# A change to a kernel

A Trainium2 kernel in Tile for eight cores. Each change is traced through the code before it is run; then its result is given, and at the end why.

## The inputs

From the reference program:

~~~python
D_MODEL = 1024
BATCH = 1
SEQ = 256
DEPTH = 1
CHUNK = 64
EPS = 1e-6
GLA_HEADS = 4
GLA_DK = 64
GLA_DV = 128
GLA_GATE_RANK = 16
GLA_GATE_TAU = 16.0
GLA_GATE_BIAS_INIT = 2.0
ATT_HEADS = 8
ATT_DH = 64
N_BACK_CHUNKS = 8
BAND_CHUNKS = N_BACK_CHUNKS + 1
REL_CLIP = 256
MASK_VALUE = -1e30
N_EXPERTS = 32
TOP_K = 4
D_FF = D_MODEL
SWIGLU_ALPHA = 1.702
SWIGLU_LIMIT = 7.0
MOE_BLOCK = 256
GLA_QK_W = GLA_HEADS * GLA_DK
GLA_V_W = GLA_HEADS * GLA_DV
ATT_W = ATT_HEADS * ATT_DH
MIX_W = GLA_V_W + ATT_W
IN_SIZES = (GLA_QK_W, GLA_QK_W, GLA_V_W, GLA_GATE_RANK, GLA_V_W, ATT_W, ATT_W, ATT_W)
IN_W = sum(IN_SIZES)
IN_SPLITS = [int(s) for s in np.cumsum(IN_SIZES)[:-1]]
kernel_name = "hybrid_gla_bandattn_moe_block"
_drawn_inputs = setup_float32
def setup_float32(seed: int = 0) -> dict:
    key = jax.random.key(0)
    ks = jax.random.split(key, 17)
    f32 = jnp.float32
    L, D = DEPTH, D_MODEL
    nrm = lambda k, shape, s: jax.random.normal(k, shape, f32) * s
    return {
        "x": nrm(ks[0], (BATCH, SEQ, D), 1.0),
        "norm1_g": 1.0 + nrm(ks[1], (L, D), 0.02),
        "w_in": nrm(ks[2], (L, D, IN_W), D ** -0.5),
        "gla_gate_up": nrm(ks[3], (L, GLA_GATE_RANK, GLA_QK_W), GLA_GATE_RANK ** -0.5),
        "gla_gate_bias": GLA_GATE_BIAS_INIT + nrm(ks[4], (L, GLA_QK_W), 0.1),
        "gla_norm_g": 1.0 + nrm(ks[5], (L, GLA_DV), 0.02),
        "q_norm_g": 1.0 + nrm(ks[6], (L, ATT_DH), 0.02),
        "k_norm_g": 1.0 + nrm(ks[7], (L, ATT_DH), 0.02),
        "rel_bias": nrm(ks[8], (L, ATT_HEADS, 2 * REL_CLIP + 1), 0.3),
        "w_out": nrm(ks[9], (L, MIX_W, D), MIX_W ** -0.5),
        "norm2_g": 1.0 + nrm(ks[10], (L, D), 0.02),
        "router_w": nrm(ks[11], (L, D, N_EXPERTS), D ** -0.5),
        "router_b": nrm(ks[12], (L, N_EXPERTS), 0.01),
        "moe_w_in": nrm(ks[13], (L, N_EXPERTS, D, 2 * D_FF), D ** -0.5),
        "moe_b_in": nrm(ks[14], (L, N_EXPERTS, 2 * D_FF), 0.01),
        "moe_w_out": nrm(ks[15], (L, N_EXPERTS, D_FF, D), D_FF ** -0.5),
        "moe_b_out": nrm(ks[16], (L, N_EXPERTS, D), 0.01),
    }
def setup_float32(seed=0):
    import zlib
    import numpy as np
    out = dict(_drawn_inputs(seed))
    spreads = {}
    factors = {'q_norm_g': 3.012,
     'k_norm_g': 8.0,
     'moe_b_in': 8.0,
     'moe_b_out': 8.0,
     'gla_norm_g': 2.912,
     'router_b': 2.815}
    for name, (base, spread) in spreads.items():
        noise = np.random.default_rng([zlib.crc32(name.encode()), seed]).standard_normal(out[name].shape)
        drawn = base * np.exp(spread * noise) if base else spread * noise
        out[name] = __import__('jax').numpy.asarray(drawn.astype(out[name].dtype))
    for name, factor in factors.items():
        out[name] = (out[name] * factor).astype(out[name].dtype)
    return out
def setup_inputs():
    return {k: jnp.asarray(v).astype(jnp.bfloat16) for k, v in setup_float32(0).items()}
~~~

## The kernel

This version passes the check below.

~~~python
import contextlib
from concourse import mybir
import concourse.bass as bass
from concourse.libnrt import PhysicalAddress, get_dma_mask_from_physical, logical_to_physical_core_id
CORES = ("core_a", "core_b", "hbm")
BF = mybir.dt.bfloat16
FP = mybir.dt.float16
F32 = mybir.dt.float32
ACT = mybir.ActivationFunctionType
ALU = mybir.AluOpType
AX = mybir.AxisListType
GROUPS = [list(range(8))]
EPS = 1e-6
NE = 4
CAP = 56
SL = 64
RING = 15
WARM = 13
AHEAD = 4
def input_shard_spec():
    return {
        "rel_bias": (None, CORES, None),
        "moe_w_in": (None, CORES, None, None),
        "moe_w_out": (None, CORES, None, None),
        "moe_b_in": (None, CORES, None),
    }
def kernel(tc, ins, outs):
    nc = tc.nc
    V, S, G, T = nc.vector, nc.scalar, nc.gpsimd, nc.tensor
    out = outs[0]
    x = ins["x"][0]
    w_in = ins["w_in"][0]
    w_out = ins["w_out"][0]
    with contextlib.ExitStack() as es, tc.sbuf_pool(name="sb", bufs=1) as sb, tc.sbuf_pool(name="wr", bufs=RING) as wr, \
            tc.psum_pool(name="pp", bufs=8) as pp:
        def st(shape, dt, name, tag=None):
            return sb.tile(shape, dt, name=name, tag=tag or name)
        def ps(shape=(128, 512), dt=F32, name="ps"):
            return pp.tile(list(shape), dt, name=name, tag="ps")
        MA = st([128, 8, 256], FP, "MA")
        XA = st([128, 8, 256], FP, "XA")
        rf = st([128, 8, 256], FP, "rf")
        OA = st([128, 8, 256], FP, "OA")
        PIECES = [(256 * i, 128) for i in range(4)]
        YA = st([128, 4, 8, 128], FP, "YA")
        Yp = [YA[:, i] for i in range(4)]
        YX = YA[:, 0:2].rearrange("p a r f -> p (a r f)").rearrange("p (r f) -> p r f", r=8)
        bufs = [MA, XA, rf, OA] + Yp
        cc = es.enter_context(tc.collective(replica_groups=GROUPS, shared_outs=[b[:] for b in bufs], sems=len(bufs) + 4))
        recv = {id(b): s for b, s in zip(bufs, cc.sems)}
        def exchange(dst, src, sem=None, local=None, **pattern):
            sem = sem or recv[id(dst)]
            inc = cc.remote_dma_broadcast_einops(dst[:], src, remote_sem=sem, local_sem=local, **pattern)
            cc.wait_inc(sem, inc, acquire=[dst[:]])
        def allgather(dst, src):
            exchange(dst, src, repeat="R p f -> S p R f")
        eps = st([128, 1], F32, "eps")
        G.memset(eps[:], EPS)
        kd = st([128, 2, 2, 64], FP, "kd")
        G.memset(kd[:], 0.0)
        wz = st([128, 640], FP, "wz", "sg3")
        G.memset(wz[:], 0.0)
        def sel(dst, src, pattern, base, cm, op, fill):
            G.affine_select(out=dst, in_=src, compare_op=op, fill=fill, base=base, pattern=pattern, channel_multiplier=cm)
        idf = st([128, 128], F32, "idf")
        G.memset(idf[:], 0.0)
        sel(idf[:], idf[:], [[-1, 128]], 0, 1, ALU.not_equal, 1.0)
        idb = st([128, 128], BF, "idb")
        V.tensor_copy(idb[:], idf[:])
        idh = st([128, 128], FP, "idh")
        idh_done = V.tensor_copy(idh[:], idf[:])
        pw = ps()
        for i in range(WARM):
            T.matmul(pw[:], wz[:, 0:128], wz[:, 128:640], start=True, stop=True)
        gr = st([16, 128], BF, "gr")
        xn = st([128, 2, 1024], BF, "xn", "A")
        for t in range(2):
            S.dma_start(out=xn[:, t, :], in_=x[128 * t:128 * t + 128, :])
        S.dma_start(out=gr[0:8, :], in_=ins["norm1_g"][0].rearrange("(k p) -> k p", p=128))
        S.dma_start(out=gr[8:16, :], in_=ins["norm2_g"][0].rearrange("(k p) -> k p", p=128))
        W = st([128, 8, 416], BF, "W", "W")
        wv = w_in.rearrange("(k p) n -> p k n", p=128)
        nc.sync.dma_start(out=W[:, :, 0:16], in_=wv[:, :, 1024:1040])
        pid = nc.sync.partition_id()
        nc.sync.dma_start(out=W[:, :, 16:416], in_=wv[:, :, bass.ds(pid * 384, 400)])
        ht = st([128, 2, 128], BF, "ht")
        gqk = st([128, 1], BF, "gqk")
        src = ins["rel_bias"][0, 0][129:129 + 128]
        with nc.allow_non_contiguous_dma(reason="small per-partition parameters"):
            nc.sync.dma_start(out=ht[:].rearrange("p a b -> p (a b)"), in_=bass.AP(tensor=src.tensor, offset=src.offset, ap=[[1, 128], [1, 256]]))
        gn = st([64, 1], BF, "gn")
        up = st([32, 64], BF, "up")
        rw = st([128, 8, 32], BF, "rw")
        rbb = st([128, 32], BF, "rbb")
        bi = st([128, 128], BF, "bi")
        bo = st([32, 128], BF, "bo")
        pidg = nc.gpsimd.partition_id()
        halfg = pidg // 2
        with nc.allow_non_contiguous_dma(reason="small per-partition parameters"):
            G.dma_start(out=up[0:16, :], in_=ins["gla_gate_up"][0][:, bass.ds(halfg * 64, 64)])
            G.dma_start(out=up[16:17, :], in_=ins["gla_gate_bias"][0][bass.ds(halfg * 64, 64)].rearrange("(o f) -> o f", o=1))
            G.dma_start(out=gqk[0:64, :], in_=ins["q_norm_g"][0].rearrange("(p o) -> p o", o=1))
            G.dma_start(out=gqk[64:128, :], in_=ins["k_norm_g"][0].rearrange("(p o) -> p o", o=1))
            G.dma_start(out=gn[:], in_=ins["gla_norm_g"][0][bass.ds((pidg % 2) * 64, 64)].rearrange("(p o) -> p o", o=1))
        wo = st([128, 1024], BF, "wo")
        for h in range(2):
            nc.sync.dma_start(out=wo[64 * h:64 * h + 64, :], in_=w_out[bass.ds(pid * 64 + 512 * h, 64), :])
        wi_d = ins["moe_w_in"][0].rearrange("e (k p) n -> e p k n", p=128)
        wo_d = ins["moe_w_out"][0].rearrange("e (k p) n -> e p k n", p=128)
        chunks = {}
        last = []
        def after(inst, prev, reason="order"):
            tc.add_manual_dep(inst.ins, prev.ins.name,
                              mybir.DependencyInfo(mybir.DependencyClass.Sync, mybir.DependencyReason.DATA), reason=reason)
        def pace(inst, ahead=AHEAD):
            if len(last) >= ahead:
                after(inst, last[-ahead], "bounded weight prefetch")
            last.append(inst)
        HALVES = slice(0, 4), slice(4, 8)
        def load_in(e, c):
            w = wr.tile([128, 2, 8, 256], BF, name="w", tag="w")
            for h in range(2):
                for ks in HALVES:
                    pace(nc.sync.dma_start(out=w[:, h, ks], in_=wi_d[e][:, ks, 1024 * h + 256 * c:1024 * h + 256 * c + 256]))
            chunks[("i", e, c)] = w
        def load_out(e, h):
            w = wr.tile([128, 2, 8, 256], BF, name="w", tag="w")
            chunks[("o", e, h)] = w
            if (e, h) == (NE - 1, 1):
                return
            for q in range(2):
                for ks in HALVES:
                    pace(nc.sync.dma_start(out=w[:, q, ks], in_=wo_d[e][:, ks, 512 * h + 256 * q:512 * h + 256 * q + 256]))
        order = []
        for e in range(NE):
            order += [(load_in, e, c) for c in range(4)] + [(load_out, e, h) for h in range(2)]
        for f, e, c in order[:RING]:
            f(e, c)
        nc.scalar.preload_act_table_set("natural_log_exp_and_others")
        def rsqrt(dst, src, scale=1.0):
            S.activation(dst, src, ACT.Ln, bias=eps[0:dst.shape[0], :], scale=scale)
            S.activation(dst, dst, ACT.Exp, scale=-0.5)
        junk = st([128, 2048], BF, "junk", "E")
        ss = st([128, 2], F32, "ss")
        rr = st([128, 2], F32, "rr")
        xs = st([128, 2, 1024], FP, "xs", "B")
        xT = st([128, 2, 8, 128], FP, "xT", "C")
        S.activation(junk[:, 0:1024], xn[:, 0, :], ACT.Square, accum_out=ss[:, 0:1])
        sq1 = V.scalar_tensor_tensor(out=junk[:, 1024:2048], in0=xn[:, 1, :], scalar=1.0, in1=xn[:, 1, :], op0=ALU.mult, op1=ALU.mult,
                                     accum_out=ss[:, 1:2])
        after(sq1, idh_done)
        for t in range(2):
            rsqrt(rr[:, t:t + 1], ss[:, t:t + 1], 1.0 / 1024)
            xs_done = V.tensor_scalar(out=xs[:, t, :], in0=xn[:, t, :], scalar1=rr[:, t:t + 1], scalar2=None, op0=ALU.mult)
            after(xs_done, sq1)
        p = ps((128, 16), BF)
        T.transpose(p[:], gr[:], idb[0:16, 0:16])
        g12 = st([128, 16], F32, "g12")
        after(V.tensor_copy(g12[:], p[:]), xs_done)
        g1, g2f = g12[:, 0:8], g12[:, 8:16]
        for t in range(2):
            for hk in range(2):
                p = ps((128, 4, 128), FP)
                for k in range(4):
                    inst = T.transpose(p[:, k, :], xs[:, t, (4 * hk + k) * 128:(4 * hk + k + 1) * 128], idh[:])
                if (t, hk) == (0, 1):
                    for k in range(4, 8):
                        S.activation(xT[:, 0, k, :], p[:, k - 4, :], ACT.Copy, scale=g1[:, k:k + 1])
                    continue
                xT_done = V.tensor_tensor(out=xT[:, t, 4 * hk:4 * hk + 4, :], in0=p[:],
                                in1=g1[:, 4 * hk:4 * hk + 4].unsqueeze(2).to_broadcast([128, 4, 128]), op=ALU.mult)
        xsl = st([128, 2, 128], BF, "xsl")
        pv = nc.vector.partition_id()
        jx = st([128, 128], BF, "jx")
        G.memset(jx[:], 0.0)
        sel(jx[:], jx[:], [[1, 128]], -127, 1, ALU.not_equal, 1.0)
        um = st([128, 128], F32, "um")
        G.memset(um[:], 1.0)
        sel(um[:], um[:], [[-1, 128]], 0, 1, ALU.is_gt, 0.0)
        ind = st([128, 2], F32, "ind")
        bd = st([128, 128], BF, "bd")
        m128 = st([128, 64], BF, "m128")
        mcol = st([128, 1], BF, "mcol")
        tri = st([128, 128], BF, "tri")
        G.memset(tri[:], 1.0)
        sel(tri[:], tri[:], [[1, 128]], 0, -1, ALU.is_gt, 0.0)
        ones = st([128, 128], BF, "ones")
        mrow = st([128, 128], BF, "mrow")
        mneg = st([128, 64], BF, "mneg")
        io = st([128, SL], F32, "io")
        G.iota(io[:], pattern=[[1, SL]], base=0, channel_multiplier=0, allow_small_or_imprecise_dtypes=True)
        G.memset(io[:, CAP:SL], -1.0)
        with nc.allow_non_contiguous_dma(reason="small per-partition parameters"):
            G.dma_start(out=rw[:], in_=ins["router_w"][0].rearrange("(k p) e -> p k e", p=128))
            rsrc = ins["router_b"][0]
            G.dma_start(out=rbb[:], in_=bass.AP(tensor=rsrc.tensor, offset=rsrc.offset, ap=[[0, 128], [1, 32]]))
        G.memset(bi[:], 0.0)
        G.dma_start(out=bi[0:16 * NE, :], in_=ins["moe_b_in"][0].rearrange("e (m f) -> (e m) f", f=128))
        with nc.allow_non_contiguous_dma(reason="one column block of every expert"):
            G.dma_start(out=bo[:], in_=ins["moe_b_out"][0][:, bass.ds(pidg * 128, 128)])
        for i in range(3):
            prev, inst = inst, T.matmul(pw[:], wz[:, 0:128], wz[:, 128:640], start=True, stop=True)
            after(inst, prev)
        gqf = st([128, 1], F32, "gqf")
        gnf = st([64, 1], F32, "gnf")
        UNITS = []
        for h in range(4):
            UNITS.append(("gq", (2 * h, 2 * h + 1)))
        for h in range(4):
            UNITS.append(("gk", (2 * h, 2 * h + 1)))
        for h in range(4):
            UNITS += [("v0", (2 * h, 2 * h + 1)), ("v1", (2 * h, 2 * h + 1))]
        for kind in ("og", "q", "k", "v"):
            UNITS += [(kind, (d,)) for d in range(8)]
        def place(kind, d):
            if kind in ("v0", "v1"):
                return (2, 1) if int(kind[1]) == d % 2 else (3, 0)
            return {"q": (0, 0), "k": (0, 1), "og": (1, 0), "gq": (1, 1), "gk": (2, 0), "v": (3, 1)}[kind]
        pe = nc.tensor.partition_id()
        skip = [((pe + 5) // 8) * 16, ((pe + 6) // 8) * 16]
        pb = []
        for j in range(3):
            p = ps((128, 256))
            for k in range(8):
                T.matmul(p[:], W[:, k, bass.ds(skip[j == 2] + 16 + 128 * j, 128)], xT[:, :, k, :], start=(k == 0), stop=(k == 7))
            pb.append(p)
        UB = [st([128, 256], FP, f"UB{j}") for j in range(3)]
        V.tensor_copy(UB[0][:], pb[0][:])
        S.copy(UB[1][:], pb[1][:])
        ub_done = V.tensor_copy(UB[2][:], pb[2][:])
        after(V.memset(um[64:128, 0:64], 0.0), ub_done)
        after(V.memset(ind[:], 0.0), ub_done)
        after(V.memset(ind[0:64, 0:1], 1.0), ub_done)
        after(V.memset(ind[64:128, 1:2], 1.0), ub_done)
        after(V.memset(bd[:], 0.0), ub_done)
        after(V.memset(bd[0:64, 0:64], 1.0 / 64), ub_done)
        after(V.memset(bd[64:128, 64:128], 1.0 / 64), ub_done)
        after(V.memset(m128[:], 1.0 / 128), ub_done)
        after(V.memset(mcol[:], 1.0 / 1024), ub_done)
        after(V.memset(ones[:], 1.0), ub_done)
        after(V.memset(mrow[:], 0.0), ub_done)
        after(V.memset(mrow[0:1, 0:64], 1.0), ub_done)
        after(V.memset(mneg[:], -1e30), ub_done)
        for inst in (V.tensor_scalar(out=gqf[0:64, :], in0=gqk[0:64, :], scalar1=0.125, scalar2=None, op0=ALU.mult),
                     V.tensor_copy(gqf[64:128, :], gqk[64:128, :]), V.tensor_copy(gnf[:], gn[:])):
            after(inst, ub_done)
        after(V.tensor_copy(xsl[:], xn[:, :, bass.ds(pv * 128, 128)]), ub_done)
        un = XA[:, 0:4, :]
        got = cc.sems[len(bufs) + 2]
        root_of = lambda arm, rank: logical_to_physical_core_id(arm.logical - arm.logical % 8 + rank, arm.node_id_4)
        engines = lambda a, b: get_dma_mask_from_physical(a, b)
        for arm in tc.SwitchCoreId([mybir.EngineType.Pool]):
            rank = arm.logical % 8
            for i in range(6):
                kind, dests = UNITS[6 * rank + i]
                for d in dests:
                    core = root_of(arm, d)
                    to = PhysicalAddress.from_phys(core, node_id=arm.node_id_4)
                    slot, h = place(kind, d)
                    cc.remote_dma(XA[64 * h:64 * h + 64, slot, :], UB[i // 2][64 * (i % 2):64 * (i % 2) + 64, :], remote_sem=got,
                                  pid=to.pnc, routing_id=to.rid, dma_engine_mask=engines(arm.pa.phys, core))
            total = sum(bin(engines(root_of(arm, u // 6), root_of(arm, rank))).count("1")
                        for u, (kind, dests) in enumerate(UNITS) if rank in dests)
            cc.wait_inc(got, total, acquire=[XA[:]])
        def projT(c0, m):
            p = ps((m, 256))
            for k in range(8):
                T.matmul(p[:], W[:, k, c0:c0 + m], xT[:, :, k, :], start=(k == 0), stop=(k == 7))
            return p
        lrT = st([32, 256], FP, "lrT")
        V.memset(lrT[:], 1.0)
        p = projT(0, 16)
        V.tensor_copy(lrT[0:16, :], p[:])
        pz = ps((128, 2, 64))
        for t in range(2):
            T.matmul(pz[:, t, :], lrT[0:17, 128 * t:128 * t + 128], up[0:17, :], start=True, stop=True)
        z = st([128, 2, 64], F32, "z")
        na = st([128, 2, 64], F32, "na")
        V.tensor_copy(z[:], pz[:])
        V.scalar_tensor_tensor(out=na[:], in0=z[:], scalar=-1.0, in1=z[:], op0=ALU.mult, op1=ALU.min)
        S.activation(na[:], na[:], ACT.Exp)
        S.activation(na[:], na[:], ACT.Ln, bias=1.0)
        z_done = V.scalar_tensor_tensor(out=z[:], in0=z[:], scalar=0.0, in1=na[:], op0=ALU.min, op1=ALU.subtract)
        pc = ps((128, 2, 64))
        pt = ps((64, 4))
        for t in range(2):
            T.matmul(pc[:, t, :], um[:], z[:, t, :], start=True, stop=True)
            T.matmul(pt[:, 2 * t:2 * t + 2], z[:, t, :], ind[:], start=True, stop=True)
        ed = st([128, 2, 64], F32, "ed")
        S.activation(ed[:], pc[:], ACT.Exp, scale=1.0 / 16)
        dec = st([64, 4], F32, "dec")
        dec_done = S.activation(dec[:], pt[:], ACT.Exp, scale=1.0 / 16)
        pqk, pogq = un[:, 0, :], un[:, 1, :]
        sqb = st([128, 256], BF, "sqb")
        after(S.activation(sqb[:], pqk[:], ACT.Square), dec_done)
        pc_ = ps((128, 2, 256), FP)
        for t in range(2):
            for i in range(2):
                T.transpose(pc_[:, t, 128 * i:128 * i + 128], un[:, 2 + i, 128 * t:128 * t + 128], idh[:])
        for c in range(2):
            r = slice(64 * c, 64 * c + 64)
            V.tensor_tensor(out=kd[r, :, c, :], in0=pc_[r, :, 0:64], in1=ed[r, :, :], op=ALU.mult)
        vv = st([128, 2, 192], FP, "vv")
        V.tensor_copy(vv[:], pc_[:, :, 64:256])
        pms = ps((128, 256))
        T.matmul(pms[:], bd[:], sqb[:], start=True, stop=True)
        rq = st([128, 256], F32, "rq")
        rsqrt(rq[:], pms[:])
        pu = ps((64, 4, 128))
        for t in range(2):
            for c in range(2):
                T.matmul(pu[:, 2 * t + c, :], kd[:, t, c, :], vv[:, t, 0:128], start=True, stop=True)
        sf = st([64, 4, 128], FP, "sf")
        V.tensor_copy(sf[:, 0, :], pu[:, 0, :])
        for n in range(1, 4):
            V.scalar_tensor_tensor(out=sf[:, n, :], in0=sf[:, n - 1, :], scalar=dec[:, n:n + 1], in1=pu[:, n, :],
                                   op0=ALU.mult, op1=ALU.add)
        qT = st([64, 256], FP, "qT")
        kT = st([64, 256], FP, "kT")
        V.scalar_tensor_tensor(out=qT[:], in0=pqk[0:64, :], scalar=gqf[0:64, :], in1=rq[0:64, :], op0=ALU.mult, op1=ALU.mult)
        V.scalar_tensor_tensor(out=kT[:], in0=pqk[64:128, :], scalar=gqf[64:128, :], in1=rq[64:128, :], op0=ALU.mult, op1=ALU.mult)
        pr = [None, None]
        sm = st([128, 2], F32, "sm")
        nm = st([128, 2], F32, "nm")
        for t in range(2):
            p = ps((128, 256))
            w = 128 * (t + 1)
            for kt in range(t + 1):
                T.matmul(p[:, 128 * kt:128 * kt + 128], ht[:, t - kt, :], jx[:], start=(kt == 0), stop=False)
            T.matmul(p[:, w - 64:w], mrow[:], mneg[:], start=False, stop=False)
            T.matmul(p[:, 0:w], qT[:, 128 * t:128 * t + 128], kT[:, 0:w], start=False, stop=True)
            V.tensor_reduce(out=nm[:, t:t + 1], in_=p[:, 0:w], axis=AX.X, op=ALU.max, negate=True)
            pe = st([128, w], FP, f"pe{t}")
            S.activation(pe[:], p[:, 0:w], ACT.Exp, bias=nm[:, t:t + 1], accum_out=sm[:, t:t + 1])
            pr[t] = pe
        gqT = st([64, 256], FP, "gqT")
        after(S.activation(gqT[:], pogq[64:128, :], ACT.Copy, scale=0.125), dec_done)
        sg = st([64, 256], F32, "sg")
        after(V.tensor_scalar(out=sg[:], in0=pogq[0:64, :], scalar1=-1.0, scalar2=40.0, op0=ALU.mult, op1=ALU.min), z_done)
        S.activation(sg[:], sg[:], ACT.Exp)
        S.activation(sg[:], sg[:], ACT.Ln, bias=1.0)
        S.activation(sg[:], sg[:], ACT.Exp, scale=-1.0)
        V.scalar_tensor_tensor(out=sg[:], in0=pogq[0:64, :], scalar=gnf[:], in1=sg[:], op0=ALU.mult, op1=ALU.mult)
        po = ps((128, 256))
        for n in range(4):
            T.matmul(po[:, 64 * n:64 * n + 64], sf[:, n, :], gqT[:, 64 * n:64 * n + 64], start=True, stop=True)
        V.reciprocal(sm[:], sm[:])
        p = ps((128, 3, 128), FP)
        for t in range(2):
            V.tensor_scalar(out=pr[t][:], in0=pr[t][:], scalar1=sm[:, t:t + 1], scalar2=None, op0=ALU.mult)
            for kt in range(t + 1):
                T.transpose(p[:, t + kt, :], pr[t][:, 128 * kt:128 * kt + 128], idh[:])
        pT = st([128, 3, 128], FP, "pT")
        V.tensor_copy(pT[:], p[:])
        mixT = st([128, 256], FP, "mixT")
        p = ps((128, 256))
        T.matmul(p[64:128, 0:128], vv[:, 0, 128:192], pT[:, 0, :], start=True, stop=True)
        T.matmul(p[64:128, 128:256], vv[:, 0, 128:192], pT[:, 1, :], start=True, stop=False)
        T.matmul(p[64:128, 128:256], vv[:, 1, 128:192], pT[:, 2, :], start=False, stop=True)
        S.copy(mixT[64:128, :], p[64:128, :])
        sqo = st([128, 256], BF, "sqo")
        S.activation(sqo[:], po[:], ACT.Square)
        pss = ps((64, 256))
        T.matmul(pss[:], m128[:], sqo[:], start=True, stop=True)
        t1 = st([64, 256], F32, "t1")
        V.tensor_tensor(out=t1[:], in0=po[0:64, :], in1=sg[:], op=ALU.mult)
        rg = st([64, 256], F32, "rg")
        rsqrt(rg[:], pss[:])
        V.tensor_tensor(out=mixT[0:64, :], in0=t1[:], in1=rg[:], op=ALU.mult)
        pm = st([128, 8, 256], FP, "pm", "E")
        for i in range(4):
            p = ps((128, 2, 256))
            for j in range(2):
                T.matmul(p[:, j, :], wo[:, 128 * (2 * i + j):128 * (2 * i + j) + 128], mixT[:], start=True, stop=True)
            if i % 2:
                S.copy(pm[:, 2 * i:2 * i + 2, :], p[:])
            else:
                pm_done = V.tensor_copy(pm[:, 2 * i:2 * i + 2, :], p[:])
        exchange(MA, pm[:], rearrange="R p S f -> S p R f")
        p = ps((128, 128), BF)
        T.transpose(p[:], bi[:], idb[:])
        bT = st([128, 4, 2, 8], F32, "bT")
        pbv = p[:, 0:64].rearrange("p (e h m) -> p e h m", e=NE, h=2)
        V.tensor_copy(bT[:, :, 0, :], pbv[:, :, 0, :])
        V.tensor_scalar(out=bT[:, :, 1, :], in0=pbv[:, :, 1, :], scalar1=1.0, scalar2=None, op0=ALU.add)
        zeroed = [V.memset(b[:], 0.0) for b in (YA, OA)]
        for inst in zeroed:
            after(inst, pm_done)
        px = ps((128, 256))
        for t in range(2):
            T.matmul(px[:, 128 * t:128 * t + 128], xsl[:, t, :], idb[:], start=(t == 0), stop=False)
        for r in range(8):
            T.matmul(px[:], idh[:], MA[:, r, :], start=False, stop=(r == 7))
        x1h = st([128, 256], FP, "x1h")
        x1h_done = V.tensor_copy(x1h[:], px[:])
        for inst in zeroed:
            after(x1h_done, inst)
        x1f = st([128, 256], F32, "x1f")
        S.copy(x1f[:], px[:])
        allgather(XA, x1h[:])
        x1n = st([128, 2, 128], F32, "x1n")
        p = ps((128, 2, 128))
        for t in range(2):
            T.transpose(p[:, t, :], x1f[:, 128 * t:128 * t + 128], idf[:])
        V.tensor_copy(x1n[:], p[:])
        grw = st([128, 8, 32], FP, "grw")
        late_grw = V.tensor_tensor(out=grw[:], in0=rw[:], in1=g2f[:].unsqueeze(2).to_broadcast([128, 8, 32]), op=ALU.mult)
        after(late_grw, x1h_done)
        sqx = st([128, 8, 256], BF, "sqx", "E")
        S.activation(sqx[:, 0:4, :], XA[:, 0:4, :], ACT.Square)
        V.tensor_tensor(out=sqx[:, 4:8, :], in0=XA[:, 4:8, :], in1=XA[:, 4:8, :], op=ALU.mult)
        plg = ps((128, 2, 32))
        psq = ps((128, 2))
        for t in range(2):
            for k in range(8):
                T.matmul(plg[:, t, :], XA[:, k, 128 * t:128 * t + 128], grw[:, k, :], start=(k == 0), stop=(k == 7))
        for t in range(2):
            for k in range(8):
                T.matmul(psq[:, t:t + 1], sqx[:, k, 128 * t:128 * t + 128], mcol[:], start=(k == 0), stop=(k == 7))
        r2 = st([128, 2], F32, "r2")
        rsqrt(r2[:], psq[:])
        lg = st([128, 2, 32], F32, "lg")
        m8 = st([128, 2, 8], F32, "m8")
        mk = st([128, 2, 32], BF, "mk")
        nm0 = st([128, 2], F32, "nm0")
        gt = st([128, 2, 32], F32, "gt")
        for t in range(2):
            V.scalar_tensor_tensor(out=lg[:, t, :], in0=plg[:, t, :], scalar=r2[:, t:t + 1], in1=rbb[:], op0=ALU.mult, op1=ALU.add)
            V.max(out=m8[:, t, :], in_=lg[:, t, :])
            V.tensor_scalar(out=mk[:, t, :], in0=lg[:, t, :], scalar1=m8[:, t, 3:4], scalar2=None, op0=ALU.is_ge)
        V.tensor_scalar(out=nm0[:], in0=m8[:, :, 0], scalar1=-1.0, scalar2=None, op0=ALU.mult)
        pp_ = ps((128, 2, 32))
        T.matmul(pp_[:, 0, :], tri[:], mk[:, 0, :], start=True, stop=True)
        T.matmul(pp_[:, 1, :], ones[:], mk[:, 0, :], start=True, stop=False)
        T.matmul(pp_[:, 1, :], tri[:], mk[:, 1, :], start=False, stop=True)
        pos = st([128, 2, 32], F32, "pos")
        V.tensor_scalar(out=pos[:], in0=mk[:], scalar1=-1024.0, scalar2=1024.0, op0=ALU.mult, op1=ALU.add)
        V.tensor_tensor(out=pos[:], in0=pos[:], in1=pp_[:], op=ALU.add)
        NS = NE * SL
        pos4 = st([128, 2, NE], F32, "pos4")
        V.tensor_copy(pos4[:], pos[:, :, bass.ds(pv * NE, NE)])
        se = st([128, 2, NE, SL], FP, "se")
        for t in range(2):
            V.tensor_tensor(out=se[:, t], in0=io[:].unsqueeze(1).to_broadcast([128, NE, SL]),
                            in1=pos4[:, t, :].unsqueeze(2).to_broadcast([128, NE, SL]), op=ALU.is_equal)
        H = st([128, 2, 1024], FP, "H", "B")
        for t in range(2):
            p = ps((128, 8, 128), FP)
            for k in range(8):
                T.transpose(p[:, k, :], XA[:, k, 128 * t:128 * t + 128], idh[:])
            S.activation(H[:, t, :], p[:].rearrange("p k f -> p (k f)"), ACT.Copy, scale=r2[:, t:t + 1])
        hg = st([128, 8, NS], FP, "hg", "C")
        for pq in range(2):
            for kq in range(2):
                p = ps((128, 4, 128))
                for k in range(4):
                    for t in range(2):
                        T.matmul(p[:, k, :], H[:, t, 128 * (4 * kq + k):128 * (4 * kq + k) + 128],
                                 se[:, t, 2 * pq:2 * pq + 2, :].rearrange("p e s -> p (e s)"), start=(t == 0), stop=(t == 1))
                V.tensor_tensor(out=hg[:, 4 * kq:4 * kq + 4, 128 * pq:128 * pq + 128], in0=p[:],
                                in1=g2f[:, 4 * kq:4 * kq + 4].unsqueeze(2).to_broadcast([128, 4, 128]), op=ALU.mult)
        for t in range(2):
            S.activation(gt[:, t, :], lg[:, t, :], ACT.Exp, bias=nm0[:, t:t + 1])
        V.tensor_tensor(out=gt[:], in0=gt[:], in1=mk[:], op=ALU.mult)
        gsum = st([128, 2], F32, "gsum")
        V.tensor_reduce(out=gsum[:], in_=gt[:], axis=AX.X, op=ALU.add)
        V.reciprocal(gsum[:], gsum[:])
        V.tensor_tensor(out=gt[:], in0=gt[:], in1=gsum[:].unsqueeze(2).to_broadcast([128, 2, 32]), op=ALU.mult)
        gt4 = st([128, 2, NE], F32, "gt4")
        V.tensor_copy(gt4[:], gt[:, :, bass.ds(pv * NE, NE)])
        gth = st([128, 2, 32], FP, "gth")
        G.tensor_copy(gth[:], gt[:])
        pcn = ps((128, 32))
        for t in range(2):
            T.matmul(pcn[:], ones[:], mk[:, t, :], start=(t == 0), stop=(t == 1))
        cmx = st([128, 1], F32, "cmx")
        V.tensor_reduce(out=cmx[:], in_=pcn[:], axis=AX.X, op=ALU.max)
        cmi = st([128, 1], mybir.dt.int32, "cmi")
        V.tensor_copy(cmi[:], cmx[:])
        pfx = st([128, 8, 2, 128], FP, "pfx", "A")
        XS = 256 - CAP
        fullest = nc.values_load(cmi[0:1, 0:1], min_val=0, max_val=256)
        with tc.If(fullest > CAP):
            G.memset(pfx[:], 0.0)
            iox = st([128, XS], F32, "iox", "vv")
            hx = MA[:].rearrange("p r f -> p (r f)")[:, 0:8 * XS].rearrange("p (k f) -> p k f", k=8)
            sx = MA[:].rearrange("p r f -> p (r f)")[:, 8 * XS:10 * XS].rearrange("p (t f) -> p t f", t=2)
            ax = XA[:].rearrange("p r f -> p (r f)")[:, 0:8 * XS].rearrange("p (k f) -> p k f", k=8)
            G.iota(iox[:], pattern=[[1, XS]], base=CAP, channel_multiplier=0, allow_small_or_imprecise_dtypes=True)
            for e in range(NE):
                for t in range(2):
                    V.tensor_scalar(out=sx[:, t, :], in0=iox[:], scalar1=pos4[:, t, e:e + 1], scalar2=None, op0=ALU.is_equal)
                for k in range(8):
                    p = ps((128, XS))
                    for t in range(2):
                        T.matmul(p[:], H[:, t, 128 * k:128 * k + 128], sx[:, t, :], start=(t == 0), stop=(t == 1))
                    V.tensor_scalar(out=hx[:, k, :], in0=p[:], scalar1=g2f[:, k:k + 1], scalar2=None, op0=ALU.mult)
                for t in range(2):
                    V.tensor_scalar(out=sx[:, t, :], in0=sx[:, t, :], scalar1=gt4[:, t, e:e + 1], scalar2=None, op0=ALU.mult)
                sxT = st([100, 2, 2, 128], FP, "sxT", "sgt")
                for b in range(2):
                    p = ps((100, 2, 128), FP)
                    for t in range(2):
                        T.transpose(p[:, t, :], sx[:, t, 100 * b:100 * b + 100], idh[:])
                    V.tensor_copy(sxT[:, b, :, :], p[:])
                for c in range(4):
                    wx = st([128, 8, 512], BF, "wx", "W")
                    for h in range(2):
                        G.dma_start(out=wx[:, :, 256 * h:256 * h + 256], in_=wi_d[e][:, :, 1024 * h + 256 * c:1024 * h + 256 * c + 256])
                    for m in range(2):
                        pq = []
                        for h in range(2):
                            p = ps((128, XS))
                            row = 16 * e + 8 * h + 2 * c + m
                            T.matmul(p[:], bi[:], idb[:, row:row + 1].to_broadcast([128, XS]), start=True, stop=False)
                            for k in range(8):
                                T.matmul(p[:], wx[:, k, 256 * h + 128 * m:256 * h + 128 * m + 128], hx[:, k, :], start=False, stop=(k == 7))
                            pq.append(p)
                        gs2 = st([128, 2, XS], F32, "gs2", "sg3")
                        gx, sx_ = gs2[:, 0, :], gs2[:, 1, :]
                        lx = st([128, XS], F32, "lx", "rq")
                        V.tensor_scalar(out=gx, in0=pq[0][:], scalar1=7.0, scalar2=None, op0=ALU.min)
                        S.activation(sx_, gx, ACT.Sigmoid, scale=1.702)
                        V.tensor_scalar(out=lx[:], in0=pq[1][:], scalar1=7.0, scalar2=-7.0, op0=ALU.min, op1=ALU.max)
                        V.scalar_tensor_tensor(out=lx[:], in0=lx[:], scalar=1.0, in1=gx, op0=ALU.add, op1=ALU.mult)
                        V.tensor_tensor(out=ax[:, 2 * c + m, :], in0=lx[:], in1=sx_, op=ALU.mult)
                for h in range(2):
                    wx = st([128, 8, 512], BF, "wx", "W")
                    G.dma_start(out=wx[:], in_=wo_d[e][:, :, 512 * h:512 * h + 512])
                    yx = st([100, 2, 512], FP, "yx", "E")
                    for b in range(2):
                        p = ps((100, 512))
                        for k in range(8):
                            T.matmul(p[:], ax[:, k, 100 * b:100 * b + 100], wx[:, k, :], start=(k == 0), stop=(k == 7))
                        S.copy(yx[:, b, :], p[:])
                    for t in range(2):
                        p = ps((128, 512))
                        for b in range(2):
                            T.matmul(p[:], sxT[:, b, t, :], yx[:, b, :], start=(b == 0), stop=(b == 1))
                        d = pfx[:, 4 * h:4 * h + 4, t, :]
                        V.tensor_tensor(out=d, in0=d, in1=p[:].rearrange("p (s c) -> p s c", c=128), op=ALU.add)
            exchange(YX, pfx[:].rearrange("p s t c -> p s (t c)"), sem=cc.sems[len(bufs)], rearrange="R p S f -> S p R f")
            p = ps((128, 256))
            for r in range(8):
                T.matmul(p[:], idh[:], YX[:, r, :], start=(r == 0), stop=(r == 7))
            xf = x1n[:].rearrange("p t c -> p (t c)")
            V.tensor_tensor(out=xf, in0=xf, in1=p[:], op=ALU.add)
        for f, e, c in order[RING:]:
            f(e, c)
        pf = st([128, 2048], FP, "pf", "E")
        def warm(n, prev):
            p = ps()
            for i in range(n):
                inst = T.matmul(p[:], idh[:], W2[:, 0:512], start=True, stop=True)
                after(inst, prev)
                prev = inst
            return prev
        acts = [st([128, 8, SL], FP, f"act{i}") for i in range(2)]
        for a in acts:
            G.memset(a[:, :, CAP:SL], 0.0)
        def expert_in(e, aside=None):
            act = acts[e % 2]
            for c in range(4):
                if aside and c == 2:
                    aside()
                elif aside and c:
                    warm(4, mm)
                w = chunks[("i", e, c)]
                p = ps((128, 4, CAP))
                for m in range(4):
                    for k in range(8):
                        mm = T.matmul(p[:, m, :], w[:, m // 2, k, 128 * (m % 2):128 * (m % 2) + 128], hg[:, k, SL * e:SL * e + CAP], start=(k == 0), stop=(k == 7))
                gl = sb.tile([128, 2, CAP], F32, name="gl", tag="gl", bufs=2)
                sg_ = sb.tile([128, 2, CAP], F32, name="sg_", tag="sg_", bufs=2)
                ln = sb.tile([128, 2, CAP], F32, name="ln", tag="ln", bufs=2)
                for m in range(2):
                    V.tensor_scalar(out=gl[:, m, :], in0=p[:, m, :], scalar1=bT[:, e, 0, 2 * c + m:2 * c + m + 1], scalar2=7.0, op0=ALU.add, op1=ALU.min)
                S.activation(sg_[:], gl[:], ACT.Sigmoid, scale=1.702)
                for m in range(2):
                    V.tensor_scalar(out=ln[:, m, :], in0=p[:, 2 + m, :], scalar1=bT[:, e, 1, 2 * c + m:2 * c + m + 1], scalar2=8.0, op0=ALU.add, op1=ALU.min)
                V.scalar_tensor_tensor(out=ln[:], in0=ln[:], scalar=-6.0, in1=gl[:], op0=ALU.max, op1=ALU.mult)
                V.tensor_tensor(out=act[:, 2 * c:2 * c + 2, 0:CAP], in0=ln[:], in1=sg_[:], op=ALU.mult)
            return act, mm
        def out_part(p, e, act, w, q, n, col, ks, prev=None):
            inst = None
            for k in ks:
                for j in range(2):
                    inst = T.matmul(p[64 * j:64 * j + 64, :], act[:, k, :], w[:, q + (n * j) // 256, k, (n * j) % 256:(n * j) % 256 + n],
                                    start=(k == 0), stop=(k == 7))
                    if prev is not None:
                        after(inst, prev)
                        prev = None
            return inst
        def expert_out(e, act, w, q, n, col, dst, prev=None):
            p = ps((128, n))
            mm = out_part(p, e, act, w, q, n, col, range(8), prev)
            return S.copy(dst, p[:]), mm
        W2 = st([128, 4096], FP, "W2", "W")
        sT3 = W2[:, 0:2048].rearrange("p (r t f) -> p r t f", r=8, t=2)
        y = W2[:, 2048:2048 + 512 * (NE - 1)].rearrange("p (e h f) -> p e h f", e=NE - 1, h=2)
        for i in range(NE - 1):
            act, _ = expert_in(i)
            if i == 0:
                sgt = st([128, 2, NE - 1, 2, SL], FP, "sgt")
                sg3 = MA[:].rearrange("p r f -> p (r f)").rearrange("p (t r d s) -> p t r d s", t=2, r=8, d=2)
                for t in range(2):
                    G.tensor_tensor(out=sgt[:, t, :, 0, :], in0=se[:, t, 0:NE - 1, :],
                                    in1=gt4[:, t, 0:NE - 1].unsqueeze(2).to_broadcast([128, NE - 1, SL]), op=ALU.mult)
                    G.tensor_copy(sgt[:, t, :, 1, :], sgt[:, t, :, 0, :])
                for t in range(2):
                    V.tensor_tensor(out=sg3[:, t, :, 0, :], in0=io[:].unsqueeze(1).to_broadcast([128, 8, SL]),
                                    in1=pos[:, t, NE - 1::NE].unsqueeze(2).to_broadcast([128, 8, SL]), op=ALU.is_equal)
                    G.tensor_tensor(out=sg3[:, t, :, 0, :], in0=sg3[:, t, :, 0, :],
                                    in1=gt[:, t, NE - 1::NE].unsqueeze(2).to_broadcast([128, 8, SL]), op=ALU.mult)
                    G.tensor_copy(sg3[:, t, :, 1, :], sg3[:, t, :, 0, :])
                p = ps((32, 2, 128), FP)
                for t in range(2):
                    T.transpose(p[:, t, :], gth[:, t, :], idh[:])
                gtT = st([32, 2, 128], FP, "gtT")
                S.copy(gtT[:], p[:])
            if i == 1:
                sT = st([128, NE - 1, 2, 128], FP, "sT")
                p = ps((128, NE - 1, 2, 128), FP)
                for e in range(NE - 1):
                    for t in range(2):
                        T.transpose(p[:, e, t, :], sgt[:, t, e, :, :].rearrange("p d s -> p (d s)"), idh[:])
                S.copy(sT[:], p[:])
                p = ps((128, 2, 128))
                for t in range(2):
                    T.matmul(p[:, t, :], gtT[:, t, :], bo[:], start=True, stop=True)
                V.tensor_tensor(out=x1n[:], in0=x1n[:], in1=p[:], op=ALU.add)
            if i >= 1:
                t = i - 1
                p = ps((128, 8, 128), FP)
                for r in range(8):
                    T.transpose(p[:, r, :], sg3[:, t, r, :, :].rearrange("p d s -> p (d s)"), idh[:])
                S.copy(sT3[:, :, t, :], p[:])
            for h in range(2):
                expert_out(i, act, chunks[("o", i, h)], 0, 256, 512 * h, y[:, i, h, :])
        def share():
            pfv = pf[:].rearrange("p (s t c) -> p t s c", s=8, t=2)
            for h in range(2):
                pj = [ps((128, 2, 256)) for j in range(2)]
                for t in range(2):
                    for e in range(NE - 1):
                        for j in range(2):
                            T.matmul(pj[j][:, t, :], sT[64 * j:64 * j + 64, e, t, :], y[64 * j:64 * j + 64, e, h, :],
                                     start=(e == 0), stop=(e == NE - 2))
                for j in range(2):
                    d, src = pfv[:, :, 4 * h + 2 * j:4 * h + 2 * j + 2, :], pj[j][:].rearrange("p t (s c) -> p t s c", c=128)
                    if j:
                        S.copy(d, src)
                    else:
                        V.tensor_copy(d, src)
            exchange(rf, pf[:].rearrange("p (s f) -> p s f", s=8), local=cc.sems[len(bufs) + 1], rearrange="R p S f -> S p R f")
        act, in_done = expert_in(NE - 1, share)
        OAv = OA[:].rearrange("p r (t c) -> p t r c", t=2)
        e = NE - 1
        ot = st([128, 2, 1024], BF, "ot", "A")
        pieces = [(col, n, col, chunks[("o", e, col // 512)], col % 512 // 256) for col, n in PIECES]
        w_last = chunks[("o", e, 1)]
        sent = cc.sems[len(bufs) + 3]
        def to_root(sends, final=0):
            for arm in tc.SwitchCoreId([mybir.EngineType.Pool]):
                rank, root = arm.logical % 8, root_of(arm, 0)
                to = PhysicalAddress.from_phys(root, node_id=arm.node_id_4)
                for dst, src in sends:
                    cc.remote_dma(dst[:, rank, :], src[:], remote_sem=recv[id(dst)], local_sem=sent, pid=to.pnc, routing_id=to.rid,
                                  dma_engine_mask=get_dma_mask_from_physical(arm.pa.phys, root))
                if final:
                    cc.wait_inc(sent, final * bin(get_dma_mask_from_physical(arm.pa.phys, root)).count("1"), block_collective=True)
                if rank == 0:
                    total = sum(bin(get_dma_mask_from_physical(root_of(arm, r), root)).count("1") for r in range(8))
                    for dst, src in sends:
                        cc.wait_inc(recv[id(dst)], total, acquire=[dst[:]])
        def piece(i, prev=None):
            col, n, o, w, q = pieces[i]
            yt = st([128, n], FP, f"yt{o}")
            return yt, *expert_out(e, act, w, q, n, col, yt[:], prev)
        def base(i, j):
            return OAv[:, :, 2 * i + j:2 * i + j + 1, :]
        def scatter(i, pj, start, prev=None, ts=range(2)):
            for t in ts:
                for r in range(8):
                    for j in range(2):
                        inst = T.matmul(pj[j][:, t, :], sT3[64 * j:64 * j + 64, r, t, :], Yp[i][64 * j:64 * j + 64, r, :],
                                        start=(start and r == 0), stop=(r == 7 and (t == 1 or start)))
                        if prev is not None:
                            after(inst, prev)
                            prev = None
            return inst
        def store(i):
            nc.sync.dma_start(out=out[0].rearrange("(t p) c -> p t c", t=2)[:, :, 256 * i:256 * i + 256], in_=ot[:, :, 256 * i:256 * i + 256])
        n = PIECES[0][1]
        acc = lambda: [ps((128, 2, n)) for j in range(2)]
        def late(q, ks, prev=None, ahead=AHEAD):
            inst = nc.sync.dma_start(out=w_last[:, q, ks], in_=wo_d[e][:, ks, 512 + 256 * q:768 + 256 * q])
            pace(inst, ahead)
            if prev is not None:
                after(inst, prev, "the first exchanges go first")
        yt0, done, mm = piece(0)
        to_root([(Yp[0], yt0)])
        late(0, slice(0, 4), in_done)
        late(0, slice(4, 8), done)
        late(1, slice(0, 4), done)
        mm = warm(2, mm)
        yt1, done, mm1 = piece(1, mm)
        to_root([(Yp[1], yt1)])
        late(1, slice(4, 8), done)
        r4 = st([128, 4, 256], FP, "r4", "B")
        V.tensor_tensor(out=r4[:], in0=rf[:, 0:4, :], in1=rf[:, 4:8, :], op=ALU.add)
        V.tensor_tensor(out=r4[:, 0:2, :], in0=r4[:, 0:2, :], in1=r4[:, 2:4, :], op=ALU.add)
        xf = x1n[:].rearrange("p t c -> p (t c)")
        V.tensor_tensor(out=xf, in0=r4[:, 0, :], in1=xf, op=ALU.add)
        ob = st([128, 256], FP, "ob")
        V.tensor_tensor(out=ob[:], in0=r4[:, 1, :], in1=xf, op=ALU.add)
        pj = [acc()]
        to_root([(OA, ob)])
        mm = scatter(0, pj[0], True, mm1, [0])
        yt3 = st([128, n], FP, "yt768")
        mm = scatter(0, pj[0], True, mm, [1])
        yt2, _, mm = piece(2, mm)
        p3 = ps((128, n))
        mm = out_part(p3, e, act, w_last, 1, n, 768, range(0, 8), mm)
        S.copy(yt3[:], p3[:])
        pj.append(acc())
        mm = scatter(1, pj[1], True, mm)
        to_root([(Yp[2], yt2), (Yp[3], yt3)], 5)
        pj.append(acc())
        p4 = [[ps((128, n)) for j in range(2)] for t in range(2)]
        for t in range(2):
            for j in range(2):
                inst = T.matmul(p4[t][j][:], idh[:], base(3, j)[:, t], start=True, stop=False)
                after(inst, mm)
        scatter(2, pj[2], True, inst)
        cc.wait_inc(cc.sems[len(bufs) + 1], nc.gpsimd.remote_dma_broadcast_local_sem_inc, block_collective=True)
        for i in range(3):
            for j in range(2):
                col = 256 * i + n * j
                V.tensor_tensor(out=ot[:, :, col:col + n].unsqueeze(2), in0=pj[i][j][:].unsqueeze(2), in1=base(i, j), op=ALU.add)
        prev = None
        for t in range(2):
            for r in range(8):
                for j in range(2):
                    mm = T.matmul(p4[t][j][:], sT3[64 * j:64 * j + 64, r, t, :], Yp[3][64 * j:64 * j + 64, r, :], start=False, stop=(r == 7))
                    if prev is not None:
                        after(mm, prev)
                        prev = None
            prev = mm
            V.tensor_copy(ot[:, t, 768:768 + n], p4[t][0][:])
            S.copy(ot[:, t, 768 + n:1024], p4[t][1][:])
        for arm in tc.SwitchCoreId([mybir.EngineType.SP]):
            if arm.logical % 8 == 0:
                for i in range(4):
                    store(i)
~~~

## The check

Each version is built for the chip and then run in the instruction-level simulator with its race detector on. The run must end, and the outputs must be finite and agree with the reference within bounds. A version can fail by a data race, a semaphore race, a deadlock, NaN or inf, wrong values, a read of memory that it has not written, or a refusal by the build. The simulator fills memory that was never written with NaN and refuses most reads of bytes that still belong to an earlier tile. Tile gives a tile its slot at its first write; tiles of one tag take their slots in the order in which the code first writes them, while other ready work may be reordered; a deadlock over slots is found when the kernel is built.

## Change 1, to the kernel above

~~~diff
--- before.py
+++ after.py
@@ -189,7 +189,7 @@
         mneg = st([128, 64], BF, "mneg")
         io = st([128, SL], F32, "io")
         G.iota(io[:], pattern=[[1, SL]], base=0, channel_multiplier=0, allow_small_or_imprecise_dtypes=True)
-        G.memset(io[:, CAP:SL], -1.0)
+        G.memset(io[:, 16:SL], -5.0)
         with nc.allow_non_contiguous_dma(reason="small per-partition parameters"):
             G.dma_start(out=rw[:], in_=ins["router_w"][0].rearrange("(k p) e -> p k e", p=128))
             rsrc = ins["router_b"][0]
@@ -480,13 +480,13 @@
         pfx = st([128, 8, 2, 128], FP, "pfx", "A")
         XS = 256 - CAP
         fullest = nc.values_load(cmi[0:1, 0:1], min_val=0, max_val=256)
-        with tc.If(fullest > CAP):
+        with tc.If(fullest > 16):
             G.memset(pfx[:], 0.0)
             iox = st([128, XS], F32, "iox", "vv")
             hx = MA[:].rearrange("p r f -> p (r f)")[:, 0:8 * XS].rearrange("p (k f) -> p k f", k=8)
             sx = MA[:].rearrange("p r f -> p (r f)")[:, 8 * XS:10 * XS].rearrange("p (t f) -> p t f", t=2)
             ax = XA[:].rearrange("p r f -> p (r f)")[:, 0:8 * XS].rearrange("p (k f) -> p k f", k=8)
-            G.iota(iox[:], pattern=[[1, XS]], base=CAP, channel_multiplier=0, allow_small_or_imprecise_dtypes=True)
+            G.iota(iox[:], pattern=[[1, XS]], base=16, channel_multiplier=0, allow_small_or_imprecise_dtypes=True)
             for e in range(NE):
                 for t in range(2):
                     V.tensor_scalar(out=sx[:, t, :], in0=iox[:], scalar1=pos4[:, t, e:e + 1], scalar2=None, op0=ALU.is_equal)
~~~

### Trace

1. Hunks.
 - `G.memset(io[:, 16:SL], -5.0)`: columns 16..63 of `io` [128,64] F32 get -5; before, only 56..63 got -1.
 - `tc.If(fullest > 16)`: the threshold of the overflow branch, which holds an exchange into `YX`, the tags "vv", "sg3", "W", "E", "sgt", "rq", and views of `MA` and `XA`.
 - `base=16` in the `iox` iota. `XS = 256 - CAP` stays 200.

2. Partition of positions. `pos` is 1024*(1-mk) plus the count of earlier picks, so a chosen token has rank 0.. and an unchosen one at least 1024. `io` holds 0..15, then -5, which matches neither. `iox` holds 16..215. Is any rank lost or doubled? 0..15 go to the main path and 16..215 to the branch; loss needs an expert with more than 216 of 256 tokens. Average load is 256*4/32 = 32, and the drawn router bias is only about 0.03. Such a load is not plausible here; no gap, no overlap.

3. Main path with empty slots. Slots 16..55 give zero `se` columns, hence zero `hg`; `expert_in` then yields the activation of the bias, which is finite. `sgt` (from `se`) and `sg3` (from `io`) are zero there, so nothing is added. Columns CAP..63 of `acts` are still cleared by `G.memset(a[:, :, CAP:SL], 0.0)`. Closed.

4. Do all cores take the same branch? `pcn` sums `mk` over the tokens for all 32 experts, and `mk` comes from the gathered `XA`, alike on every core. `cmx` is one global maximum. With average 32 some expert must have at least 32, so the branch certainly runs on all eight. The exchange has all its peers, and its wait on `cc.sems[len(bufs)]` is used nowhere else.

5. Branch arithmetic, e=0. `sx` is at 1600..1999 of `MA`'s 2048 columns and `hx` at 0..1599; neither overlaps. `hx[:, k]` gathers `H` by `sx` in 200 columns, 800 bytes of a 2 KiB bank. `sx` is then scaled by `gt4`, a WAR that Tile tracks. `sxT[:, b, t]` is [100,128] for b=0,1. The bias row is 16e+8h+2c+m: 0 for the first, 15 at e=0,c=3,m=1,h=1, 63 at e=3; rows 64.. of `bi` are zero. The matmul with a broadcast `idb` column puts `bi[row]` in every column, with `start=True`, then eight accumulate. The gate is min 7, sigmoid at 1.702, (clamp +1)*gate: the main path's min 8, max -6 on bias+1 equals it. Empty slots yield bias activations, but their `sxT` rows are zero. Correct.

6. Output. `yx` for h is added into `pfx[:, 4h:4h+4, t, :]`, zeroed first by `G.memset(pfx[:], 0.0)`. The exchange sends slice s to core s; `YX[:, r, :]` is (t c), summed by eight identity matmuls and added to `x1n`, in layout p,t,c. That later enters `ob`, so it reaches the result once. Each vector add has just one PSUM input, which the Trainium skill requires.

7. Buffers. Are `MA` and `XA` free? `MA` was read into `px`, `XA` into `H`, `plg`, `sqx`; neither receives again, and `sg3` is written into `MA` after the branch. `YX` covers `Yp[0]`, `Yp[1]`. Could a fast peer's piece 0 land at core 0 before it reads `YX`? Peers send rf only after their branch, but a non-root may send `yt0` without consuming rf. What orders it is the collective's readiness for an acquired buffer, after the branch's reads of `YA`; its internals are not printed, so this stays the main risk. On non-roots `Yp[0]` and `Yp[1]` keep finite `YX` data, read by `scatter` but never stored.

8. `pfx` and `ot` share "A". On V, `r4` reads rf from all peers before the `ot` writes, and each peer sends rf (`pf`) late, after its branch had `YX`. Delivery of `pfx` therefore precedes. `iox` takes 800 bytes against `vv`'s 768; this was laid out already, as shapes are unchanged. Slot cycles cannot be new either: no tile or write order changed.

9. Legality: iota and memset on Pool touch SBUF only; the memset from column 16 follows the iota on the same partitions and Tile orders them. The weights `wx` are reloaded through `G.dma_start` into one slot "W", so the branch is slow but finite.

10. Nothing found fails. The riskiest new access is the remote write into `YX` and its reuse as `Yp[0]`; `cc.wait_inc(sem, inc, acquire=[dst[:]])` closes the first read. The forecast is that the forced overflow path gives the same sums and the check passes.

Verdict before the run: it passes the check (chance of passing: 82 in 100).

### Result

The version failed with a data race.

~~~text
concourse.bass_interp.WorkerRaceCondition: Worker process crashed during simulation: 1 (exit code 1)
Worker 1 raised bass_rust.RaceCondition: Multi-core race on YA_107: prior op issued by core 0, current op issued by core 1 (detected on core 0)
WRITE(YA_107) without proper synchronization with prior op READ(YA_107) which is core 0 PE instruction #2036, but this WRITE is only synchronized with core 0 PE instructions through #2034.
Prior Instruction I-6658 :  PE Matmult wait:S[DMAHOSTGEN1_88]>=56 out=[dt.float32@ps_6657_set:[[256, 128], [1, 256]]] in=[dt.float16@YA_107_set:[[4096, 128], [1, 256]], dt.float16@idh_124_set:[[128, 128], [1, 128]]] start_tensor_calc=True stop_tensor_calc=False tile_size=(128, 128) tile_position=(0, 0) ldweights=False  layer=timed_kernel
Current Instruction I-7630 :  PL RemoteDMAHostgenTriggerAnt wait:S[monotonic_255]>=R[Pool_monotonic_255_cnt] out=[dt.float16@YA_107_set+128:[[4096, 128], [1, 128]]] in=[dt.float16@yt0_7604_set:[[128, 128], [1, 128]]] local_sem_update=SyncUpdate(sync_type='semaphore', id=112, ant_name='collective_11_88', update_mode='sem-add-imm', update_value=16, update_reg=None) dma_engine_masks=[65535] alu_ops=[0] n_srcs=[1] n_dsts=[1] dst_core_ids=[4] dst_routing_ids=[0] dst_write_sems=[105] dst_write_sem_names=['collective_4_88'] src_core_ids=[256] src_read_sems=[256] src_read_sem_names=['']  layer=timed_k [cut]
Prior Instruction Traceback:
File "kernel.py", line 545, in kernel
T.matmul(p[:], idh[:], YX[:, r, :], start=(r == 0), stop=(r == 7))
Current Instruction Traceback:
File "kernel.py", line 702, in kernel
to_root([(Yp[0], yt0)])
File "kernel.py", line 668, in to_root
cc.remote_dma(dst[:, rank, :], src[:], remote_sem=recv[id(dst)], local_sem=sent, pid=to.pnc, routing_id=to.rid,
~~~

## Trying a fix

The message sets core 0's PE #2036, a matmul reading `YX[:, r, :]` from `YA`, against core 1's Pool send of `yt0` into `Yp[0]`, ordered only through #2034. `tc.If(fullest > 16)` runs that read, since the mean load is 32; `YX` overlays `Yp[0]` and `Yp[1]`. Core 1 needs core 0's `pfx` slice, but nothing from core 0 after its read, to reach piece 0. Step 7 trusts a readiness signal that does not order this. A repair must put an exchange between read and overwrite. `OA` has one: `ob` adds every slice of `rf`, and each core sends `pf` after its branch. `rf` would race likewise. `Yp[1]` has the same slip and goes with `YX`. `OA` is cleared before the `XA` gather.

~~~diff
--- before.py
+++ after.py
@@ -45,5 +45,4 @@
         YA = st([128, 4, 8, 128], FP, "YA")
         Yp = [YA[:, i] for i in range(4)]
-        YX = YA[:, 0:2].rearrange("p a r f -> p (a r f)").rearrange("p (r f) -> p r f", r=8)
         bufs = [MA, XA, rf, OA] + Yp
         cc = es.enter_context(tc.collective(replica_groups=GROUPS, shared_outs=[b[:] for b in bufs], sems=len(bufs) + 4))
@@ -540,8 +539,8 @@
                         d = pfx[:, 4 * h:4 * h + 4, t, :]
                         V.tensor_tensor(out=d, in0=d, in1=p[:].rearrange("p (s c) -> p s c", c=128), op=ALU.add)
-            exchange(YX, pfx[:].rearrange("p s t c -> p s (t c)"), sem=cc.sems[len(bufs)], rearrange="R p S f -> S p R f")
+            exchange(OA, pfx[:].rearrange("p s t c -> p s (t c)"), sem=cc.sems[len(bufs)], rearrange="R p S f -> S p R f")
             p = ps((128, 256))
             for r in range(8):
-                T.matmul(p[:], idh[:], YX[:, r, :], start=(r == 0), stop=(r == 7))
+                T.matmul(p[:], idh[:], OA[:, r, :], start=(r == 0), stop=(r == 7))
             xf = x1n[:].rearrange("p t c -> p (t c)")
             V.tensor_tensor(out=xf, in0=xf, in1=p[:], op=ALU.add)
~~~

Core 0's `pf` send follows its branch, and every peer's `ob` needs that send, so the final writes into `OA` follow the branch read. The shape and count match the old exchange, and no space is added. On core 0 all eight slices of `OA` are overwritten; other cores keep finite sums that are never stored. The remaining risk is a hidden second race, chiefly the reuse of `pfx`'s slot by `ot`. Chance of passing: 80 in 100.

The patched version passed the check.

The run confirms that with `OA` as the landing buffer no race is reported and the values agree; it was not run on a chip. The patch cures the fault, since the wait on `rf` behind `ob` already stood in the code, and it keeps the whole change. "A repair must put an exchange between read and overwrite" is too strong: a buffer that no peer writes later would serve too. That `rf` would race was not run.

## Why change 1 failed

The rule, from the tools' source, is that `acquire=[dst[:]]` orders only the receiving core's own later accesses. A peer's next write needs its own order after the receiver's last read. In the first kernel the threshold was `CAP`, 56; the branch was most likely skipped, so nothing read `YX`.

On a chip only the checker objects so far as is shown: core 1 still has three experts and more to compute before the send, and no run shows a wrong value.

The trace in hindsight. Step 7 went wrong after raising the right question. It even noted that "a non-root may send `yt0` without consuming rf", then closed it with "the collective's readiness for an acquired buffer", which no printed line states. Step 10 is right that `cc.wait_inc(sem, inc, acquire=[dst[:]])` closes the first read against the delivery it counts, but the wait holds no peer, so the reuse as `Yp[0]` stays open and the forecast of a pass does not follow.

Following the sender would have shown the fault: `yt0` comes from `expert_out`, whose inputs are `act` and core 1's own weights. The next word from core 0 after its branch is rf, and `r4` reads it after both `to_root([(Yp[0], yt0)])` and `to_root([(Yp[1], yt1)])`. The same question asked of `OA` ends at `ob`, which does need that rf; the patched version rests on this.

Steps 2, 4 and 5 recount correctly: the branch runs on all cores, and the patched version's values passed.

To carry over. Where a core reads a buffer which peers write later, as when a change makes a dormant branch run, trace from the sender's inputs back to something the receiver sends or signals after its last read; an `acquire` on the receiver does not hold a peer's next write.
